# Rescheduling the gate accumulation, the Strassen left-operand preparation and the mLSTM numerator steps in the fused hybrid-layer kernel

A Trainium2 kernel in Tile, reviewed for correctness before it was run.

## The reference

~~~python
import math
import jax, jax.numpy as jnp
from jax import lax
import numpy as np
D_MODEL = 1024
BATCH = 1
SEQ = 256
DEPTH = 1
ATT_HEADS = 8
ATT_HEAD_DIM = D_MODEL // ATT_HEADS
ATT_WIDTH = ATT_HEADS * ATT_HEAD_DIM
MOBA_BLOCK = 256
MOBA_TOPK = 3
Q_CHUNK = 16
REL_BUCKETS = 32
REL_MAX_DIST = 128
ML_HEADS = 4
ML_HEAD_DIM = D_MODEL // ML_HEADS
ML_WIDTH = ML_HEADS * ML_HEAD_DIM
ML_CHUNK = 64
CONV_WIDTH = 4
EPS = 1e-6
NEG_INF = -1e30
SPLIT = [ATT_WIDTH] * 4 + [ML_WIDTH] * 5 + [ML_HEADS, ML_HEADS] + [D_MODEL, D_MODEL]
D_IN = sum(SPLIT)
SPLIT_IDX = tuple(int(i) for i in np.cumsum(SPLIT)[:-1])
kernel_name = 'moba_mlstm_gated_hybrid'
def _rmsnorm(x, w):
    xf = x.astype(jnp.float32)
    y = xf * lax.rsqrt(jnp.mean(xf * xf, axis=-1, keepdims=True) + EPS)
    return (y * w.astype(jnp.float32)).astype(x.dtype)
def _rel_bucket(dist):
    max_exact = REL_BUCKETS // 2
    n = jnp.maximum(dist, 0)
    nf = jnp.maximum(n, 1).astype(jnp.float32)
    large = max_exact + (jnp.log(nf / max_exact) / math.log(REL_MAX_DIST / max_exact)
                         * (REL_BUCKETS - max_exact)).astype(jnp.int32)
    large = jnp.minimum(large, REL_BUCKETS - 1)
    return jnp.where(n < max_exact, n, large)
def _moba_attention(q, k, v, rel_bias):
    B, H, S, d = q.shape
    nb = -(-S // MOBA_BLOCK)
    s_pad = nb * MOBA_BLOCK
    topk = min(MOBA_TOPK, nb)
    pad = ((0, 0), (0, 0), (0, s_pad - S), (0, 0))
    kp = jnp.pad(k, pad)
    vp = jnp.pad(v, pad)
    k_blocks = kp.reshape(B, H, nb, MOBA_BLOCK, d)
    v_blocks = vp.reshape(B, H, nb, MOBA_BLOCK, d)
    k_mean = jnp.mean(k_blocks.astype(jnp.float32), axis=3)
    bias_hb = rel_bias.T.astype(jnp.float32)
    scale = d ** -0.5
    bi = jnp.arange(B)[:, None, None, None]
    hi = jnp.arange(H)[None, :, None, None]
    hi5 = jnp.arange(H)[None, :, None, None, None]
    blk_ids = jnp.arange(nb)
    offs = jnp.arange(MOBA_BLOCK)
    def chunk(start):
        qc = lax.dynamic_slice_in_dim(q, start, Q_CHUNK, axis=2).astype(jnp.float32)
        qpos = start + jnp.arange(Q_CHUNK)
        qblk = start // MOBA_BLOCK
        gate = jnp.einsum('bhqd,bhnd->bhqn', qc, k_mean)
        gate = jnp.where(blk_ids < qblk, gate, NEG_INF)
        _, idx = lax.top_k(gate, topk)
        sel_ok = idx < qblk
        k_sel = k_blocks[bi, hi, idx]
        v_sel = v_blocks[bi, hi, idx]
        kpos_sel = idx[..., None] * MOBA_BLOCK + offs
        bias_sel = bias_hb[hi5, _rel_bucket(qpos[:, None, None] - kpos_sel)]
        logit_sel = jnp.einsum('bhqd,bhqkjd->bhqkj', qc, k_sel) * scale + bias_sel
        logit_sel = jnp.where(sel_ok[..., None], logit_sel, NEG_INF)
        logit_sel = logit_sel.reshape(B, H, Q_CHUNK, topk * MOBA_BLOCK)
        own_start = qblk * MOBA_BLOCK
        k_own = lax.dynamic_slice_in_dim(kp, own_start, MOBA_BLOCK, axis=2)
        v_own = lax.dynamic_slice_in_dim(vp, own_start, MOBA_BLOCK, axis=2)
        dist_own = qpos[:, None] - (own_start + offs)[None, :]
        bias_own = bias_hb[:, _rel_bucket(dist_own)]
        logit_own = jnp.einsum('bhqd,bhjd->bhqj', qc, k_own) * scale + bias_own
        logit_own = jnp.where(dist_own >= 0, logit_own, NEG_INF)
        p = jax.nn.softmax(jnp.concatenate([logit_sel, logit_own], axis=-1), axis=-1)
        p_sel = p[..., :topk * MOBA_BLOCK].reshape(B, H, Q_CHUNK, topk, MOBA_BLOCK)
        p_own = p[..., topk * MOBA_BLOCK:]
        o = (jnp.einsum('bhqkj,bhqkjd->bhqd', p_sel, v_sel)
             + jnp.einsum('bhqj,bhjd->bhqd', p_own, v_own))
        return o.astype(q.dtype)
    starts = jnp.arange(S // Q_CHUNK) * Q_CHUNK
    out = lax.map(chunk, starts)
    return jnp.moveaxis(out, 0, 2).reshape(B, H, S, d)
def _causal_dwconv(u, w, b):
    y = lax.conv_general_dilated(u, w[:, None, :].astype(u.dtype), (1,), [(CONV_WIDTH - 1, 0)],
                                 dimension_numbers=('NWC', 'WIO', 'NWC'),
                                 feature_group_count=u.shape[-1])
    return y + b.astype(u.dtype)
def _mlstm_chunkwise(q, k, v, ig, fg):
    B, NH, S, dh = q.shape
    L = ML_CHUNK
    nc = S // L
    def to_chunks(t):
        return jnp.moveaxis(t.reshape((B, NH, nc, L) + t.shape[3:]), 2, 0)
    logf = jax.nn.log_sigmoid(fg)
    causal = jnp.tril(jnp.ones((L, L), dtype=bool))
    def step(carry, xs):
        C, n, m = carry
        qc, kc, vc, igc, lfc = xs
        b = jnp.cumsum(lfc, axis=-1)
        log_d = jnp.where(causal, b[..., :, None] - b[..., None, :] + igc[..., None, :], -jnp.inf)
        m_t = jnp.maximum(b + m[..., None], jnp.max(log_d, axis=-1))
        d_mat = jnp.exp(log_d - m_t[..., None])
        inter = jnp.exp(b + m[..., None] - m_t)
        s = jnp.einsum('bhtd,bhsd->bhts', qc, kc) * d_mat
        num = (inter[..., None] * jnp.einsum('bhtd,bhde->bhte', qc, C)
               + jnp.einsum('bhts,bhse->bhte', s, vc))
        den = inter * jnp.einsum('bhtd,bhd->bht', qc, n) + jnp.sum(s, axis=-1)
        h = num / jnp.maximum(jnp.abs(den), jnp.exp(-m_t))[..., None]
        b_last = b[..., -1]
        w_log = b_last[..., None] - b + igc
        m_new = jnp.maximum(b_last + m, jnp.max(w_log, axis=-1))
        decay = jnp.exp(b_last + m - m_new)
        w_s = jnp.exp(w_log - m_new[..., None])
        C_new = decay[..., None, None] * C + jnp.einsum('bhs,bhsd,bhse->bhde', w_s, kc, vc)
        n_new = decay[..., None] * n + jnp.einsum('bhs,bhsd->bhd', w_s, kc)
        return (C_new, n_new, m_new), h
    init = (jnp.zeros((B, NH, dh, dh), jnp.float32),
            jnp.zeros((B, NH, dh), jnp.float32),
            jnp.zeros((B, NH), jnp.float32))
    _, hs = lax.scan(step, init, (to_chunks(q), to_chunks(k), to_chunks(v),
                                  to_chunks(ig), to_chunks(logf)))
    return jnp.moveaxis(hs, 0, 2).reshape(B, NH, S, dh)
def _hybrid_layer(x, c, w_ada, b_ada, norm_w, w_in, q_norm_w, k_norm_w, rel_bias, conv_w, conv_b,
                  b_igate, b_fgate, ml_norm_w, w_att_proj, w_ml_proj, w_out):
    B, S, _ = x.shape
    f32 = jnp.float32
    ada = c @ w_ada + b_ada
    shift, scale, gate = jnp.split(ada[:, None, :], 3, axis=-1)
    h = _rmsnorm(x, norm_w) * (1 + scale) + shift
    (qa, ka, va, za, qm, km, vm, zm, om, ig, fg, ga, gm) = jnp.split(h @ w_in, SPLIT_IDX, axis=-1)
    def heads(t, nh):
        return t.reshape(B, S, nh, -1).transpose(0, 2, 1, 3)
    def merge(t):
        return t.transpose(0, 2, 1, 3).reshape(B, S, -1)
    qa = _rmsnorm(heads(qa, ATT_HEADS), q_norm_w)
    ka = _rmsnorm(heads(ka, ATT_HEADS), k_norm_w)
    ya = merge(_moba_attention(qa, ka, heads(va, ATT_HEADS), rel_bias))
    ya = (ya * jax.nn.silu(za)) @ w_att_proj
    qk = jax.nn.silu(_causal_dwconv(jnp.concatenate([qm, km], axis=-1), conv_w, conv_b))
    qm, km = jnp.split(qk, 2, axis=-1)
    hm = _mlstm_chunkwise(heads(qm, ML_HEADS).astype(f32),
                          heads(km, ML_HEADS).astype(f32) * (ML_HEAD_DIM ** -0.5),
                          heads(vm, ML_HEADS).astype(f32),
                          (ig + b_igate).astype(f32).transpose(0, 2, 1),
                          (fg + b_fgate).astype(f32).transpose(0, 2, 1))
    hm = jax.nn.sigmoid(heads(om, ML_HEADS).astype(f32)) * hm
    hm = _rmsnorm(hm, ml_norm_w.reshape(ML_HEADS, 1, ML_HEAD_DIM))
    ym = (merge(hm).astype(x.dtype) * jax.nn.silu(zm)) @ w_ml_proj
    y = jax.nn.sigmoid(ga) * ya + jax.nn.sigmoid(gm) * ym
    return x + gate * (y @ w_out)
def setup_inputs(seed: int = 0) -> dict:
    key = jax.random.key(seed)
    ks = jax.random.split(key, 18)
    f32 = jnp.float32
    def nrm(k, shape, s):
        return jax.random.normal(k, shape, f32) * s
    D = D_MODEL
    return {
        'x': nrm(ks[0], (BATCH, SEQ, D), 1.0),
        'c': nrm(ks[1], (BATCH, D), 1.0),
        'w_ada': nrm(ks[2], (DEPTH, D, 3 * D), 0.5 * D ** -0.5),
        'b_ada': nrm(ks[3], (DEPTH, 3 * D), 0.02),
        'norm_w': 1.0 + nrm(ks[4], (DEPTH, D), 0.02),
        'w_in': nrm(ks[5], (DEPTH, D, D_IN), D ** -0.5),
        'q_norm_w': 1.0 + nrm(ks[6], (DEPTH, ATT_HEAD_DIM), 0.02),
        'k_norm_w': 1.0 + nrm(ks[7], (DEPTH, ATT_HEAD_DIM), 0.02),
        'rel_bias': nrm(ks[8], (REL_BUCKETS, ATT_HEADS), 0.5),
        'conv_w': nrm(ks[9], (DEPTH, CONV_WIDTH, 2 * ML_WIDTH), CONV_WIDTH ** -0.5),
        'conv_b': nrm(ks[10], (DEPTH, 2 * ML_WIDTH), 0.02),
        'b_igate': nrm(ks[11], (DEPTH, ML_HEADS), 0.1),
        'b_fgate': jnp.linspace(3.0, 6.0, ML_HEADS, dtype=f32)[None, :] + nrm(ks[12], (DEPTH, ML_HEADS), 0.1),
        'ml_norm_w': 1.0 + nrm(ks[13], (DEPTH, ML_WIDTH), 0.02),
        'w_att_proj': nrm(ks[14], (DEPTH, ATT_WIDTH, D), ATT_WIDTH ** -0.5),
        'w_ml_proj': nrm(ks[15], (DEPTH, ML_WIDTH, D), ML_WIDTH ** -0.5),
        'w_out': nrm(ks[16], (DEPTH, D, D), D ** -0.5),
    }
def reference(x, c, w_ada, b_ada, norm_w, w_in, q_norm_w, k_norm_w, rel_bias, conv_w, conv_b,
              b_igate, b_fgate, ml_norm_w, w_att_proj, w_ml_proj, w_out):
    for l in range(DEPTH):
        x = _hybrid_layer(x, c, w_ada[l], b_ada[l], norm_w[l], w_in[l], q_norm_w[l], k_norm_w[l],
                          rel_bias, conv_w[l], conv_b[l], b_igate[l], b_fgate[l], ml_norm_w[l],
                          w_att_proj[l], w_ml_proj[l], w_out[l])
    return x
_drawn_inputs = setup_inputs
def setup_inputs(seed=0):
    import zlib
    import numpy as np
    out = dict(_drawn_inputs(seed))
    spreads = {}
    factors = {'b_ada': 3.751,
     'norm_w': 8.0,
     'q_norm_w': 8.0,
     'k_norm_w': 8.0,
     'rel_bias': 2.821,
     'conv_b': 8.0,
     'b_igate': 8.0,
     'ml_norm_w': 8.0}
    for name, (base, spread) in spreads.items():
        noise = np.random.default_rng([zlib.crc32(name.encode()), seed]).standard_normal(out[name].shape)
        drawn = base * np.exp(spread * noise) if base else spread * noise
        out[name] = __import__('jax').numpy.asarray(drawn.astype(out[name].dtype))
    for name, factor in factors.items():
        out[name] = (out[name] * factor).astype(out[name].dtype)
    return out
~~~

## The kernel before

This version passed the check below.

Parts that the change does not touch are left out, as marked.

~~~python
import math
from contextlib import ExitStack
import concourse.bass as bass
import concourse.tile as tile
from concourse import mybir
from concourse._compat import with_exitstack
from concourse.masks import make_identity
F32 = mybir.dt.float32
F32R = mybir.dt.float32r
AF = mybir.ActivationFunctionType
OP = mybir.AluOpType
AX = mybir.AxisListType
D = 1024
S = 256
KT = 8
AH, AD = 8, 128
MH, MD = 4, 256
EPS = 1e-6
NEG = -1e30
BUCKETS = 32
RING, WS_AT = 1152, 80
COL = dict(qa=0, ka=1024, va=2048, za=3072, qm=4096, km=5120, vm=6144, zm=7168, om=8192,
           ig=9216, fg=9220, ga=9224, gm=10248)
D_IN = 11272
P_NW, P_SH, P_SC, P_GT, NPRM = 0, 8, 16, 24, 32
P_CB, P_CW, P_ML, P_QN, P_KN, P_G, NPRM2 = 0, 16, 80, 88, 89, 90, 91
P1_LOADS = "A0 W0 A1 W1 A2 W2 A3 W3 A4 W4 A5 W5 A6 W6 A7 W7".split()
P1_STEPS = ("R0 R1 R2 R3 K5 T0 t0 T1 T2 C0 w0 U0 H0 G0 B0 P0 x0 z0 y0 t2 B1 t1 L1 c1 a1 w1 k1 v0 Q0 q0 n0 T3 m0 "
            + "".join(f"b{k} i{k} U{k} j{k} G{k} x{k} " + ("t3 " if k == 2 else "") + f"L2 c{k + 1} z{k} y{k} a{k + 1} "
                      f"w{k + 1} k{k + 1} v{k} e{k} " for k in range(1, 7))
            + "b7 i7 U7 j7 G7 x7 z7 y7 v7 P7 Q7 q7 N7 M7").split()
WARM = 1
KX = 248
NR = 1536 + KX + 8
def rel_bucket_starts():
    first, ratio = BUCKETS // 2, math.log(128 / (BUCKETS // 2))
    out = []
    for dist in range(S):
        if dist < first:
            out.append(dist)
        else:
            out.append(min(first + int(math.log(dist / first) / ratio * (BUCKETS - first) + 1e-9),
                           BUCKETS - 1))
    return out
@with_exitstack
def tile_hybrid(ctx: ExitStack, tc: tile.TileContext, x, c, params, params2, rel_t, w_row, ada_mod, ada_gate,
                w_in, w_att_proj, w_ml_proj, w_out, out):
    nc = tc.nc
    PS = bass.MemoryType.PSUM
# ... lines 50 to 55 left out
    consts = ctx.enter_context(tc.tile_pool(name="consts", bufs=1))
    rawp = ctx.enter_context(tc.tile_pool(name="rawp", bufs=6))
    dram = ctx.enter_context(tc.tile_pool(name="dram", bufs=1, space=bass.MemoryType.DRAM))
    ctx.enter_context(tc.manual_schedule())
    ident = consts.tile([128, 128], F32, name="ident")
    ones = consts.tile([128, 128], F32, name="ones")
    prm = consts.tile([128, NPRM], F32, name="prm")
    prm2 = consts.tile([128, NPRM2], F32, name="prm2")
    relT = consts.tile([AH, BUCKETS], F32, name="relT")
    rvec = consts.tile([AH, 384], F32, name="rvec")
    hTh = consts.tile([128, KT, S], F32R, name="hTh")
    hTl = consts.tile([128, KT, S], F32R, name="hTl")
    Ab = consts.tile([128, KT], F32, name="Ab")
    Bb = consts.tile([128, KT], F32, name="Bb")
    b1 = consts.tile([128, KT], F32, name="b1")
    mhalf = consts.tile([128, 16], F32, name="mhalf")
    qns = consts.tile([128, 1], F32, name="qns")
    ssx = consts.tile([128, 2], F32, name="ssx")
    rsx = consts.tile([128, 2], F32, name="rsx")
    rvd = dram.tile([32, AH, 384], F32, name="rvd")
    bgt = prm2[:36, P_G:P_G + 1]
    p1 = ExitStack()
    ph = p1.enter_context(tc.tile_pool(name="ph1", bufs=1, reuse_waits="tile"))
    pp = p1.enter_context(tc.tile_pool(name="ps1", bufs=1, space=PS))
    xt = ph.tile([128, 2, D], F32, name="xt")
    xnT = ph.tile([128, KT, S], F32, name="xnT")
# ... lines 82 to 92 left out
    def load_ada(k):
        t = ph.tile([128, 2, D], F32, name="adat", bufs=4)
# ... lines 95 to 97 left out
    def load_row(k):
        t = rawp.tile([128, 2048], F32, name="raw")
        for c0, c1 in ((0, 512), (512, NR)) if k < 4 else ((0, NR),):
            nc.sync.dma_start(t[:, c0:c1], w_row[k, :, c0:c1])
        wrow[k] = t
# ... lines 103 to 107 left out
    def modulation_sum(k, s):
        if s:
            sums[k] = ph.tile([128, 2], F32, name="sums", bufs=2)
# ... lines 111 to 117 left out
    def modulate(k, parts="ij"):
# ... lines 119 to 123 left out
        hf[k] = ph.tile([128, S], F32, name="hf", bufs=2)
# ... lines 125 to 127 left out
    def split_hi(k, c0, c1, copy=nc.scalar.copy):
        if k not in wsp:
            wsp[k] = (ph.tile([128, NR], F32R, name="wrh", bufs=3), ph.tile([128, NR], F32R, name="wrl", bufs=3))
# ... lines 131 to 135 left out
    def mm_row(k, ch, passes=(0, 1, 2)):
        h, l = wsp[k]
        n = 512 if ch < 3 else NR - 1536
        cs = slice(ch * 512, ch * 512 + n)
        ops = ((hTh, h), (hTl, h), (hTh, l)) if ch else ((hTh, h), (hTh, l), (hTl, h))
        for i in passes:
            a, b = ops[i]
# ... lines 143 to 147 left out
    def next_loads(n):
        while n and lp[0] < len(P1_LOADS):
            (load_ada if P1_LOADS[lp[0]][0] == "A" else load_row)(int(P1_LOADS[lp[0]][1]))
            lp[0] += 1
            n -= 1
    next_loads(4)
    diag = ph.tile([128, 2, 128], F32, name="diag")
    sq = ph.tile([128, 2, D], F32, name="sq")
    cb = ph.tile([128, D], F32, name="cb")
    pp.tile([128, 512], F32, name="aux1")
    pp.tile([128, 1024], F32, name="pm1")
    pp.tile([128, 512], F32, name="pg")
    pw = pp.tile([128, 2, 512], F32, name="warm", tag="pm0")
# ... lines 161 to 164 left out
    pc = [pp.tile([128, 512], F32, name="pc0", tag="pg"), pp.tile([128, D], F32, name="pc1", tag="pm2")]
# ... lines 166 to 180 left out
    def x_transposes(kp):
        pa = pp.tile([128, 2, 256], F32, name="xps", tag=("pm1", "aux1", "pg", "aux1")[kp])
# ... lines 183 to 192 left out
    def open_banks(last):
        if last:
            pm[3] = pp.tile([128, 2, NR - 1536], F32, name="pg")
        for i in () if last else (0, 1, 2):
            pm[i] = pp.tile([128, 2, 512], F32, name=f"pm{i}", tag=f"pm{i}")
# ... lines 198 to 211 left out
    for step in P1_STEPS:
# ... lines 213 to 215 left out
        else:
            dict(C=modulation, H=modulate, R=rel_prep, K=keep_clock, T=x_transposes, t=x_copy, B=open_banks,
                 w=lambda k: split_hi(k, 0, 512), x=lambda k: split_hi(k, 512, 1024), y=lambda k: split_hi(k, 1024, NR),
                 U=lambda k: split_low(k, nc.vector, 0, 512), z=lambda k: split_low(k, nc.vector, 512, 1024),
# ... lines 220 to 222 left out
                 P=lambda k: mm_row(k, 0), Q=lambda k: mm_row(k, 1, (0, 1)), q=lambda k: mm_row(k, 1, (2,)),
                 N=lambda k: mm_row(k, 2), M=lambda k: mm_row(k, 3),
# ... lines 225 to 228 left out
    STRASSEN = ('zm', 'om')
    def seg(kind, src, c0, name, stat=None):
        if name in STRASSEN:
            chunks.append(dict(kind="str", src=src, c0=c0, half=0, n=512, name=name, stat=stat))
            return
# ... lines 234 to 237 left out
    seg("ws", win, COL["za"], "za")
    seg("ws", win, COL["qm"], "qm")
    seg("ws", win, COL["km"], "km")
    seg("ws", watt, 0, "att", "ya")
    seg("tok", win, COL["zm"], "zm")
    seg("tok", win, COL["vm"], "vm")
    seg("tok", win, COL["om"], "om")
    seg("ws", win, COL["ga"], "ga")
    seg("ws", win, COL["gm"], "gm")
    seg("ws", wml, 0, "ml", "ym")
    seg("tok", wout, 0, "out", "y")
    NCH = len(chunks)
    C, step0, owner = {}, [], []
    for i, ch in enumerate(chunks):
        C[ch["name"], ch["half"]] = i
        step0.append(len(owner))
        owner.extend([i] * (14 if ch["kind"] == "str" else 4))
    NG = len(owner)
    for nm in STRASSEN:
        C[nm, 1] = C[nm, 0]
    def start(name, half=0):
        return step0[C[name, half]]
    def done(name, half):
        return step0[C[name, half]] + (14 if name in STRASSEN else 4)
    loads = []
    raw_of = {}
# ... lines 264 to 267 left out
    def raw_tile():
        return rawp.tile([128, 2048], F32, name="raw")
# ... lines 270 to 290 left out
    NSINGLE = 3
    GSEG = ("gm", "gm", "ml", "ml")
    gate_loads = []
    blocks = {}
    for i, ch in enumerate(chunks):
        if i < NSINGLE:
            for q in range(2):
# ... lines 298 to 305 left out
        elif ch["half"] == 0:
            for _ in range(GSEG.count(ch["name"])):
                gate_loads.append(add_load(mk_pair(ada_gate, 0, len(gate_loads))))
            for kp in range(4):
# ... lines 310 to 325 left out
    hl = ctx.enter_context(tc.tile_pool(name="hl", bufs=1, reuse_waits="tile"))
    ps = ctx.enter_context(tc.tile_pool(name="ps", bufs=1, space=PS, reuse_waits="tile"))
    SL = {}
    FREE = {'s2': 112, 's1': 96, 's4': 48}
    def free(tag):
        if tag in FREE:
            hl.tile([128, FREE.pop(tag)], F32, name="free_" + tag, bufs=1)
    def slot(tag, shape, dt, name):
        free(tag)
        return hl.tile(shape, dt, name=name, tag=tag, bufs=1)
    def aux(shape):
        return ps.tile(shape, F32, name="aux", bufs=4)
    whl = {}
    HB = 5
    pool_lo = set()
    for nm in ("qm", "km"):
        for hf in range(2):
            pool_lo.update((done(nm, hf) + 3, done(nm, hf) + 4))
    def split(g, between=()):
        ch = chunks[owner[g]]
        if ch["kind"] == "str":
            j = g - step0[owner[g]]
            w = form(ch["name"], j // 2)[:, 2 * (j % 2):2 * (j % 2) + 2]
        else:
            li, ks, cs = raw_of[g]
            w = rawt[li][:, ks, cs]
        n = ch["n"]
        at0 = WS_AT if ch["kind"] == "ws" else 0
        h = hl.tile([128, RING], F32R, name="wh", bufs=HB)[:, at0:at0 + 1024].rearrange("p (k n) -> p k n", k=2)[:, :, 0:n]
        l = hl.tile([128, RING], F32R, name="wl", bufs=HB)[:, at0:at0 + 1024].rearrange("p (k n) -> p k n", k=2)[:, :, 0:n]
        nc.scalar.copy(h, w)
        for fn, a in between:
            fn(*a)
        e = nc.gpsimd if g in pool_lo else nc.vector
        e.tensor_tensor(l, w, h.bitcast(F32), op=OP.subtract)
        whl[g] = (h, l)
# ... lines 362 to 366 left out
    T = {}
    def block(name, r, h):
        return rawt[blocks[name, r, h]]
    def form(name, p):
        if p in (4, 5):
            return T["t1" if p == 4 else "t4", name]
        return block(name, *((0, 0), (0, 1), (1, 0), (0, 0), None, None, (1, 1))[p])
    def sum_forms(name, which, u):
        us = slice(2 * u, 2 * u + 2)
        if which in (1, 4) and u == 0:
            T[f"t{which}", name] = slot("bias" if which == 1 else "s3", [128, 4, 512], F32, f"t{which}")
        o, a, b = {1: ("t1", (0, 0), (0, 1)), 3: ((0, 1), (0, 1), (1, 1)), 2: ((0, 0), "t1", (1, 1)),
                   4: ("t4", (0, 0), (1, 0))}[which]
        o, a, b = ((T[i, name] if isinstance(i, str) else block(name, *i))[:, us] for i in (o, a, b))
        nc.vector.tensor_tensor(o, a, b, op=OP.add)
    def left_sums():
        Sh = hl.tile([128, 48 + 4 * 512], F32R, name="Sh")[:, 48:].rearrange("p (s k m) -> p s k m", s=4, k=4)
        Sl = hl.tile([128, 4 * 512], F32R, name="Sl").rearrange("p (s k m) -> p s k m", s=4, k=4)
# ... lines 385 to 393 left out
        T["Sh"], T["Sl"], T["lsum"] = Sh, Sl, r
    def left_split(i):
        nc.scalar.copy(T["Sh"][:, i], T["lsum"][:, i])
        nc.gpsimd.tensor_tensor(T["Sl"][:, i], T["lsum"][:, i], T["Sh"][:, i].bitcast(F32), op=OP.subtract)
# ... lines 398 to 403 left out
    def str_evac(ci, p):
        ch, (ba, bb) = chunks[ci], mmt[ci]
        put = PIECE[ch["name"]]
        if p == 0:
            T["pa"] = hl.tile([128, 2, 512], F32, name="pa", tag="scr", bufs=2)
# ... lines 409 to 413 left out
        elif p == 3:
            T["pu"] = hl.tile([128, 2, 512], F32, name="pu", tag="scr", bufs=2)
# ... lines 416 to 420 left out
        elif p == 5:
            nc.vector.tensor_tensor(T["pa"][:, 0], ba[:, 1], T["pu"][:, 0], op=OP.add)
            put(T["pa"][:, 0], 1, 0)
        else:
            nc.vector.tensor_tensor(T["pu"][:, 0], bb[:, 0], T["pu"][:, 0], op=OP.subtract)
            put(T["pu"][:, 0], 0, 1)
# ... lines 427 to 430 left out
    def put_om(v, t, h):
        if "om" not in T:
            T["om"] = slot("s2", [128, 2, D], F32, "omt")
        nc.scalar.activation(T["om"][:, t, h * 512:h * 512 + 512], v, AF.Sigmoid)
    def put_vm(v, t, h):
        if "vm" not in T:
# ... lines 437 to 443 left out
    PIECE = dict(zm=put_zm, om=put_om, vm=put_vm)
    def qk_evac(ps_t, which, half, c0=0, n=512):
        if which + "t" not in T:
            T[which + "t"] = slot("s0" if which == "q" else "s1", [128, 2, 2, 512], F32, which + "t")
            T[which + "T"] = slot("s2" if which == "q" else "s3", [128, AH, S], F32, which + "T")
        nc.scalar.copy(T[which + "t"][:, half, :, c0:c0 + n], ps_t[:, :, 0:n])
    def qk_ms(which, half):
        sqt = hl.tile([128, 2, 512], F32, name="sqt", tag="scr", bufs=2)
        nc.scalar.activation(sqt, T[which + "t"][:, half], AF.Square)
        ms = hl.tile([128, 8], F32, name="ms", bufs=4)
# ... lines 454 to 460 left out
    def qk_T(which, half):
        tok, dst = T[which + "t"], T[which + "T"]
        sc = qns if which == "q" else prm2[:, P_KN:P_KN + 1]
        for h0 in (4 * half, 4 * half + 2):
            pa = aux([128, 2, 256])
# ... lines 466 to 470 left out
    def bias_read():
        L = 384
# ... lines 473 to 479 left out
    def gates_evac():
        gt = hl.tile([128, 2, 2, 32], F32, name="gt")
# ... lines 482 to 484 left out
    def gates_0():
        G = slot("s6", [36, 8, S], F32, "G")
# ... lines 487 to 492 left out
    def gates_1():
        G = T["G"]
# ... lines 495 to 501 left out
    def gates_2():
        G = T["G"]
        nc.scalar.activation(G[f, 3], G[f, 2], AF.Ln)
    def gates_3():
        G = T["G"]
# ... lines 507 to 510 left out
    def gates_copy():
        G = T["G"]
        nc.scalar.copy(G[0:4, 1], G[f, 5])
    def gates_4():
        G = T["G"]
        nc.vector.tensor_tensor_scan(G[0:4, 3], G[0:4, 1], G[0:4, 2], 0.0, op0=OP.add, op1=OP.add)
        GE = hl.tile([36, S], F32, name="GE")
# ... lines 518 to 521 left out
    def gates_5():
        G = T["G"]
# ... lines 524 to 526 left out
        T["md"] = dram.tile([4, S], F32, name="md")
        nc.sync.dma_start(T["md"], G[0:4, 5])
    def gates_6():
        NM = hl.tile([128, MH, 384], F32, name="NM")
# ... lines 531 to 534 left out
    def gates_7():
        NM = T["NM"]
# ... lines 537 to 540 left out
    def gates_T():
# ... lines 542 to 544 left out
        gc = hl.tile([128, 2, 36], F32, name="gc")
        nc.vector.tensor_copy(gc, pa[:, :, 0:36])
        T["gc"] = gc
    def gates_D():
        DT = T["NM"]
# ... lines 550 to 552 left out
    def att_qk(h):
# ... lines 554 to 559 left out
        P = hl.tile([128, 384], F32, name="P", bufs=3)
        st = hl.tile([128, 4], F32, name="st", bufs=3)
# ... lines 562 to 576 left out
    def att_PT(h):
        P = T["P", h][0]
# ... lines 579 to 583 left out
    def att_av(h0):
# ... lines 585 to 595 left out
        yf = hl.tile([128, 2, 256], F32, name="yf", tag="scr", bufs=2)
# ... lines 597 to 600 left out
    def ev_va(pt, half):
        if half == 0:
            T["va"] = slot("s4", [128, 2, D], F32, "vat")
        nc.scalar.copy(T["va"][:, :, half * 512:half * 512 + 512], pt)
    def ev_za(pt, half):
        if half == 0:
            T["za"] = slot("s0", [128, AH, S], F32, "zat")
        nc.scalar.activation(T["za"][:, 4 * half:4 * half + 4], pt, AF.Silu)
    def conv(pt, half, nm, q):
        if nm not in T:
            T[nm] = slot("s3" if nm == "qm" else "s0", [128, KT, S], F32, nm + "T")
        base = (0 if nm == "qm" else 8) + 4 * half
        ii = (2 * q, 2 * q + 1)
        def col(r):
            return prm2[:, r:r + 1]
        for i in ii:
            nc.scalar.activation(T[nm][:, 4 * half + i], pt[:, i], AF.Identity, scale=col(P_CW + 48 + base + i),
                                 bias=col(P_CB + base + i))
        for j in (2, 1, 0):
            sh = 3 - j
            for i in ii:
                d = T[nm][:, 4 * half + i, sh:]
                nc.vector.scalar_tensor_tensor(d, pt[:, i, :S - sh], col(P_CW + 16 * j + base + i), d,
                                               op0=OP.mult, op1=OP.add)
    def conv_silu(half, nm, q):
        d = T[nm][:, 4 * half + 2 * q:4 * half + 2 * q + 2]
        nc.scalar.activation(d, d, AF.Silu)
    def ev_att(pt, half):
        if half == 0:
            T["att"] = slot("s4", [128, KT, S], F32, "attT")
        nc.scalar.copy(T["att"][:, 4 * half:4 * half + 4], pt)
    def ev_zm(pt, half):
        if half == 0:
            T["zm"] = slot("s1", [128, 2, D], F32, "zmt")
        nc.scalar.activation(T["zm"][:, :, half * 512:half * 512 + 512], pt, AF.Silu)
    def ev_vm(pt, half):
        if half == 0:
            T["vm"] = slot("s0", [128, 2, MH, MD + 2], F32R, "vaug")
            T["vml"] = slot("s6", [128, 2, MH, MD], F32R, "vml")
            nc.gpsimd.tensor_copy(T["vm"][:, :, :, MD:MD + 2],
                                  ones[:, 0:16].rearrange("p (t h n) -> p t h n", t=2, h=MH))
        v, hs = pt.rearrange("p t (h d) -> p t h d", d=MD), slice(2 * half, 2 * half + 2)
        nc.scalar.copy(T["vm"][:, :, hs, 0:MD], v)
        nc.vector.tensor_tensor(T["vml"][:, :, hs], v, T["vm"][:, :, hs, 0:MD].bitcast(F32), op=OP.subtract)
    def ev_om(pt, half):
        if half == 0:
            T["om"] = slot("s2", [128, 2, D], F32, "omt")
        nc.scalar.activation(T["om"][:, :, half * 512:half * 512 + 512], pt, AF.Sigmoid)
    def ev_ga(pt, half):
        if half == 0:
            T["ga"] = slot("s5", [128, KT, S], F32, "gat")
        v = T["ga"][:, 4 * half:4 * half + 4]
        nc.scalar.activation(v, pt, AF.Sigmoid)
        nc.gpsimd.tensor_tensor(v, v, T["att"][:, 4 * half:4 * half + 4], op=OP.mult)
    def ev_gm(pt, half):
        if half == 0:
            T["gm"] = slot("s1", [128, KT, S], F32, "gmt")
        nc.scalar.activation(T["gm"][:, 4 * half:4 * half + 4], pt, AF.Sigmoid)
    def ev_ml(pt, half):
        if half == 0:
            T["yh"], T["yl"] = hTh, hTl
        for q in range(2):
            ks = slice(4 * half + 2 * q, 4 * half + 2 * q + 2)
            yf = hl.tile([128, 2, 256], F32, name="yf", tag="scr", bufs=2)
            nc.vector.tensor_tensor(yf, pt[:, 2 * q:2 * q + 2], T["gm"][:, ks], op=OP.mult)
            nc.vector.tensor_tensor(yf, yf, T["ga"][:, ks], op=OP.add)
            nc.scalar.copy(T["yh"][:, ks], yf)
            nc.vector.tensor_tensor(T["yl"][:, ks], yf, T["yh"][:, ks].bitcast(F32), op=OP.subtract)
    def ml_scores(h):
        qm, km = T["qm"], T["km"]
        pa = aux([128, 384])
        for kt in range(2):
            ct = 2 * h + kt
            nc.tensor.matmul(pa[:, 0:256], km[:, ct, 0:128], qm[:, ct, :], start=kt == 0, stop=kt == 1)
        for kt in range(2):
            ct = 2 * h + kt
            nc.tensor.matmul(pa[:, 256:384], km[:, ct, 128:256], qm[:, ct, 128:256], start=kt == 0, stop=kt == 1)
        nc.vector.scalar_tensor_tensor(T["NM"][:, h], pa, MD ** -0.5, T["NM"][:, h], op0=OP.mult, op1=OP.mult)
        if "SDh" not in T:
            SD = slot("s5", [128, 2, MH, 384], F32R, "SD")
            T["SDh"], T["SDl"] = SD[:, 0], SD[:, 1]
        nc.scalar.copy(T["SDh"][:, h], T["NM"][:, h])
        nc.gpsimd.tensor_tensor(T["SDl"][:, h], T["NM"][:, h], T["SDh"][:, h].bitcast(F32), op=OP.subtract)
    def ml_num(h):
        SDh, SDl, vm, vml, so = T["SDh"], T["SDl"], T["vm"], T["vml"], T["om"]
        if "den" not in T:
            T["den"] = hl.tile([128, 2, MH], F32, name="den")
            T["ssq"] = hl.tile([128, 2, MH], F32, name="ssq")
        for t in range(2):
            pa = aux([128, MD + 2])
            for s in range(t + 1):
                cs = slice(256, 384) if s else slice(t * 128, t * 128 + 128)
                nc.tensor.matmul(pa, SDh[:, h, cs], vm[:, s, h, :], start=s == 0, stop=False)
                nc.tensor.matmul(pa[:, 0:MD], SDh[:, h, cs], vml[:, s, h, :], start=False, stop=False)
                nc.tensor.matmul(pa, SDl[:, h, cs], vm[:, s, h, :], start=False, stop=s == t)
            u = so[:, t, h * MD:(h + 1) * MD]
            nc.vector.tensor_tensor(u, pa[:, 0:MD], u, op=OP.mult)
            nc.scalar.activation(T["den"][:, t, h:h + 1], pa[:, MD:MD + 1], AF.Abs)
            sqm = hl.tile([128, MD], F32, name="sqm", bufs=2)
            nc.scalar.activation(sqm, u, AF.Square, accum_out=T["ssq"][:, t, h:h + 1])
    def ml_y(hp):
        hs = slice(2 * hp, 2 * hp + 2)
        so, sz = T["om"], T["zm"]
        em = T["gc"][:, :, 32 + 2 * hp:34 + 2 * hp]
        r = hl.tile([128, 2, 2], F32, name="r", bufs=2)
        f = hl.tile([128, 2, 2], F32, name="f", bufs=2)
        nc.vector.tensor_tensor(r, T["den"][:, :, hs], em, op=OP.max)
        nc.vector.reciprocal(r, r)
        nc.vector.tensor_tensor(f, T["ssq"][:, :, hs], r, op=OP.mult)
        nc.vector.tensor_tensor(f, f, r, op=OP.mult)
        nc.gpsimd.tensor_scalar(f, f, 1.0 / MD, EPS, op0=OP.mult, op1=OP.add)
        nc.gpsimd.tensor_tensor(f, f, mhalf[:, 0:4].rearrange("p (a b) -> p a b", a=2), op=OP.pow)
        nc.gpsimd.tensor_tensor(f, f, r, op=OP.mult)
        for t in range(2):
            for hh in range(2):
                h = 2 * hp + hh
                u = so[:, t, h * MD:(h + 1) * MD]
                nc.vector.scalar_tensor_tensor(u, u, f[:, t, hh:hh + 1], sz[:, t, h * MD:(h + 1) * MD],
                                               op0=OP.mult, op1=OP.mult)
    def ml_T(kp):
        if kp == 0:
            T["ymh"] = slot("s0", [128, KT, S], F32R, "ymh")
            T["yml"] = slot("s3", [128, KT, S], F32R, "yml")
        pa = aux([128, 2, 256])
        for kk in range(2):
            for t in range(2):
                k = 2 * kp + kk
                nc.tensor.transpose(pa[:, kk, t * 128:(t + 1) * 128], T["om"][:, t, k * 128:(k + 1) * 128], ident)
        for kk in range(2):
            k = 2 * kp + kk
            wcol = prm2[:, P_ML + k:P_ML + k + 1]
            nc.scalar.activation(T["ymh"][:, k], pa[:, kk], AF.Copy, scale=wcol)
            nc.vector.scalar_tensor_tensor(T["yml"][:, k], pa[:, kk], wcol, T["ymh"][:, k].bitcast(F32),
                                           op0=OP.mult, op1=OP.subtract)
    def gate_init():
        T["cb"] = slot("bias", [128, D], F32, "cbg")
        T["gcol"] = hl.tile([128, KT], F32, name="gcol")
        nc.scalar.dma_start(T["cb"], bass.AP(tensor=c.tensor, offset=c.offset, ap=[[0, 128], [1, D]]))
    def gate_acc(j):
        w = rawt[gate_loads[j // 2]][:, j % 2]
        nc.vector.tensor_tensor_reduce(w, w, T["cb"], 1.0, prm[:, P_GT + j:P_GT + j + 1], OP.mult, OP.add,
                                       T["gcol"][:, j:j + 1])
    def gate_write():
        T["gd"] = dram.tile([KT, 128], F32, name="gd")
        nc.sync.dma_start(T["gd"].rearrange("k p -> p k"), T["gcol"])
    def gate_read():
        gd = T["gd"]
        T["gateb"] = slot("s4", [128, D], F32, "gateb")
        nc.sync.dma_start(T["gateb"], bass.AP(tensor=gd.tensor, offset=gd.offset, ap=[[0, 128], [1, D]]))
    def load_x():
        t = raw_tile()
        T["x"] = t.rearrange("p (t d) -> p t d", t=2)
        nc.sync.dma_start(T["x"], x2)
    def ev_out(pt, c0, n, t):
        cs = slice(c0, c0 + n)
        o = hl.tile([128, n], F32, name="o", tag="scr", bufs=2)
        nc.vector.tensor_tensor(o, pt, T["gateb"][:, cs], op=OP.mult)
        nc.vector.tensor_tensor(o, o, T["x"][:, t, cs], op=OP.add)
        nc.sync.dma_start(o2[:, t, cs], o)
    EV = dict(va=ev_va, za=ev_za, att=ev_att,
              zm=ev_zm, vm=ev_vm, om=ev_om, ga=ev_ga, gm=ev_gm, ml=ev_ml)
    at(0, q_scale)
    at(0, qk_evac, pm[2], "k", 0)
    at(0, gates_evac)
    at(0, qk_evac, pm[3], "k", 1, 0, KX)
    at(1, qk_ms, "k", 0)
    at(1, qk_norm, "q", 0)
    at(2, qk_ms, "q", 1)
    at(3, qk_norm, "k", 0)
    at(3, qk_norm, "q", 1)
    at(0, bias_read)
    at(4, gates_0)
    at(6, qk_T, "q", 0)
    at(7, qk_T, "k", 0)
    at(8, qk_T, "q", 1)
    at(7, qk_norm, "k", 1)
    at(10, qk_T, "k", 1)
    for h in range(AH):
        between(10 + h, att_norm, h)
        between(9 + h, att_qk, h)
        at(11 + h, att_PT, h)
        at(9 + h, att_exp, h)
    for step, fn in ((5, gates_1), (8, gates_2), (10, gates_3), (12, gates_copy), (13, gates_4), (15, gates_5),
                     (17, gates_6), (17, gates_T), (18, gates_7), (21, gates_D)):
        at(step, fn)
    for nm in ("qm", "km"):
        for hf in range(2):
            s = done(nm, hf)
            for q in range(2):
                at(s + q, lambda i, *a: conv(mmt[i], *a), C[nm, hf], hf, nm, q)
                at(s + q + 1, conv_silu, hf, nm, q)
    for q in range(2):
        at(done("za", 0) + 1 + q, att_av, 2 * q)
        at(done("za", 1) + 1 + q, att_av, 4 + 2 * q)
    s = done("km", 0)
    at(s + 3, ml_scores, 0)
    at(s + 4, ml_scores, 1)
    s = done("km", 1)
    at(s + 3, ml_scores, 2)
    at(s + 4, ml_scores, 3)
    at(start("ga"), gate_init)
    gate_left = {}
    for q, nm in enumerate(GSEG):
        s = start(nm) - 4 + 2 * (q % 2)
        at(s, gate_acc, 2 * q)
        at(s + 1, gate_acc, 2 * q + 1)
        gate_left[s + 1] = gate_loads[q]
    at(start("ml"), gate_write)
    at(start("ml") + 2, gate_read)
    at(start("qm"), left_sums)
    for i, j in enumerate((2, 0, 3, 1)):
        at(start("qm") + 1 + i, left_split, j)
    for nm in STRASSEN:
        s = start(nm)
        for w, u, g in ((1, 0, -8), (1, 1, -7), (3, 0, -6), (3, 1, -5), (2, 0, -4), (2, 1, -3), (4, 0, -2), (4, 1, -1)):
            at(s + g, sum_forms, nm, w, u)
    for hp in range(2):
        s = done("om", hp) + (4 * hp if "om" in STRASSEN else 0)
        at(s + 1, ml_num, 2 * hp)
        at(s + 2, ml_num, 2 * hp + 1)
        at(s + 3, ml_y, hp)
        at(s + 7, ml_T, 2 * hp)
        at(s + 8, ml_T, 2 * hp + 1)
    A = HB - 1
    cons = {}
    for li, g in last_use.items():
        cons.setdefault(g, []).append(li)
    consumed = set()
    mmt = {}
    def pump():
        n = 0
        while n in consumed:
            n += 1
        issue(n + 6)
    ps.tile([128, 512], F32, name="aux", bufs=4)
    early = {1: [(qk_evac, (pm[0], "q", 0))], 3: [(qk_evac, (pm[1], "q", 1)), (qk_ms, ("q", 0))]}
    stat = dict(ya=("yah", "yal"), ym=("ymh", "yml"), y=("yh", "yl"))
    for g in range(A):
        split(g)
        for fn, a in early.get(g, []):
            fn(*a)
        consumed.update(li for li in cons.get(g, []) if li not in gate_loads)
    pump()
    for g in range(NG):
        ci = owner[g]
        kp = g - step0[ci]
        ch = chunks[ci]
        if ch["kind"] == "str" and kp and kp % 2 == 0:
            str_evac(ci, kp // 2 - 1)
        if g + A < NG:
            split(g + A, hooks_between.get(g, []))
            consumed.update(li for li in cons.get(g + A, []) if li not in gate_loads)
        if kp == 0:
            if ci > 0:
                pc = chunks[ci - 1]
                if pc["name"] == "ka":
                    qk_evac(mmt[ci - 1], "k", 1, KX, 512 - KX)
                    qk_ms("k", 1)
                elif pc["kind"] == "str":
                    str_evac(ci - 1, 6)
                elif pc["name"] in EV:
                    EV[pc["name"]](mmt[ci - 1], pc["half"])
                elif pc["name"] == "out":
                    for t in range(2):
                        ev_out(mmt[ci - 1][:, t], pc["half"] * 512, 512, t)
            sh = [128, 4, 256] if ch["kind"] == "ws" else [128, 2, 512]
            if ch["kind"] == "str":
                mmt[ci] = [ps.tile(sh, F32, name="mm", bufs=2) for _ in range(2)]
            elif ci < NCH - 1:
                mmt[ci] = ps.tile(sh, F32, name="mm", bufs=2)
        for fn, a in hooks.get(g, []):
            fn(*a)
        if g in gate_left:
            consumed.add(gate_left[g])
        pump()
        if g == NG - 8:
            load_x()
        sh_, sl_ = (hTh, hTl) if ch["stat"] is None else (T[stat[ch["stat"]][0]], T[stat[ch["stat"]][1]])
        wh, wl = whl[g]
        if ci == NCH - 1:
            continue
        if ch["kind"] == "str":
            p, ba, bb = kp // 2, *mmt[ci]
            o = (ba[:, 0], ba[:, 1], ba[:, 0], bb[:, 1], bb[:, 0], ba[:, 1], bb[:, 0])[p]
            for kk in range(2):
                k = 2 * (kp % 2) + kk
                a, b = left(p, k)
                nc.tensor.matmul(o, a, wh[:, kk], start=k == 0 and p in (0, 1, 3, 4), stop=False, skip_group_check=True)
                nc.tensor.matmul(o, a, wl[:, kk], start=False, stop=False, skip_group_check=True)
                nc.tensor.matmul(o, b, wh[:, kk], start=False, stop=k == 3, skip_group_check=True)
            continue
        for kk in range(2):
            k = 2 * kp + kk
            first, last = k == 0, k == KT - 1
            if ch["kind"] == "tok":
                for t in range(2):
                    a, b = sh_[:, k, t * 128:(t + 1) * 128], sl_[:, k, t * 128:(t + 1) * 128]
                    o = mmt[ci][:, t, 0:ch["n"]]
                    nc.tensor.matmul(o, a, wh[:, kk], start=first, stop=False)
                    nc.tensor.matmul(o, a, wl[:, kk], start=False, stop=False)
                    nc.tensor.matmul(o, b, wh[:, kk], start=False, stop=last)
            else:
                for i in range(4):
                    cs = slice(i * 128, (i + 1) * 128)
                    o = mmt[ci][:, i]
                    nc.tensor.matmul(o, wh[:, kk, cs], sh_[:, k], start=first and i % 2 == 0, stop=False,
                                     skip_group_check=True)
                    nc.tensor.matmul(o, wh[:, kk, cs], sl_[:, k], start=False, stop=False, skip_group_check=True)
                    nc.tensor.matmul(o, wl[:, kk, cs], sh_[:, k], start=False, stop=last and i % 2 == 1,
                                     skip_group_check=True)
    ci = NCH - 1
    for t, c0, n in ((0, 0, 512), (1, 0, 256), (1, 256, 256)):
        pt = ps.tile([128, n], F32, name="mm", bufs=2)
        for k in range(KT):
            wh, wl = whl[step0[ci] + k // 2]
            wh, wl = wh[:, k % 2, c0:c0 + n], wl[:, k % 2, c0:c0 + n]
            a, b = T["yh"][:, k, t * 128:(t + 1) * 128], T["yl"][:, k, t * 128:(t + 1) * 128]
            nc.tensor.matmul(pt, a, wh, start=k == 0, stop=False)
            nc.tensor.matmul(pt, a, wl, start=False, stop=False)
            nc.tensor.matmul(pt, b, wh, start=False, stop=k == KT - 1)
        ev_out(pt, 512 + c0, n, t)
_OUTS = [((1, 256, 1024), 'float32')]
def _lay_out(x, c, w_ada, b_ada, norm_w, w_in, q_norm_w, k_norm_w, rel_bias, conv_w, conv_b, b_igate, b_fgate,
             ml_norm_w, w_att_proj, w_ml_proj, w_out):
    import numpy as np
    params = np.zeros((128, NPRM), x.dtype)
    params2 = np.zeros((128, NPRM2), x.dtype)
    for p, col, a in ((params, P_NW, norm_w), (params, P_SH, b_ada), (params2, P_CB, conv_b),
                      (params2, P_ML, ml_norm_w), (params2, P_QN, q_norm_w), (params2, P_KN, k_norm_w),
                      (params2, P_CW, conv_w)):
        a = a.reshape(-1, 128).T
        p[:, col:col + a.shape[1]] = a
    params2[0:4, P_G] = b_igate[0]
    params2[32:36, P_G] = b_fgate[0]
    w_row = np.concatenate([w_in[0, :, :1536 + KX], w_in[0, :, COL["ig"]:COL["ig"] + 8]], axis=1).reshape(KT, 128, NR)
    ada_mod = w_ada[0, :, :2 * D].reshape(D, 2, KT, 128).transpose(2, 1, 3, 0)
    ada_gate = w_ada[0, :, 2 * D:].reshape(D, KT, 128).transpose(2, 1, 0)
    return dict(x=x, c=c.reshape(1, D), params=params, params2=params2, rel_t=rel_bias.T, w_row=w_row, ada_mod=ada_mod, ada_gate=ada_gate,
                w_in=w_in, w_att_proj=w_att_proj, w_ml_proj=w_ml_proj, w_out=w_out)
def kernel(**inputs):
    import numpy as _np
    import concourse.bacc as _bacc
    import concourse.tile as _tile
    from concourse import mybir as _mybir
    from concourse.bass_utils import run_bass_kernel_spmd as _run
    nc = _bacc.Bacc("TRN2", target_bir_lowering=False, num_devices=1, dynamic_dma_scratch_size=2048)
    arrays, args = {}, []
    for name, a in _lay_out(**{k: _np.asarray(v) for k, v in inputs.items()}).items():
        a = _np.ascontiguousarray(a)
        arrays[f"in_{name}_dram"] = a
        args.append(nc.dram_tensor(f"in_{name}_dram", a.shape, _mybir.dt.from_np(a.dtype), kind="ExternalInput").ap())
    for i, (shape, dtype) in enumerate(_OUTS):
        dt = _mybir.dt.from_np(_np.dtype(dtype))
        args.append(nc.dram_tensor(f"out_{i}_dram", shape, dt, kind="ExternalOutput").ap())
    with _tile.TileContext(nc) as tc:
        tile_hybrid(tc, *args)
    r = _run(nc, [arrays], core_ids=[0])
    return r.results[0]["out_0_dram"]
~~~

## The change

The change re-times work hooked onto the main matmul loop; no arithmetic is altered. The output-gate vector is accumulated and broadcast earlier, from the middle of the `ga` segment into `gm`. The left sums for the Strassen products start two steps earlier, and their hi/lo splits are spread four steps apart across the `qm` and `km` segments. The mLSTM numerator, normalisation and transpose steps move two steps later, so that they do not crowd the end of `om`.

~~~diff
--- before.py
+++ after.py
@@ -797,26 +797,26 @@
     at(s + 4, ml_scores, 1)
     s = done("km", 1)
     at(s + 3, ml_scores, 2)
     at(s + 4, ml_scores, 3)
-    at(start("ga"), gate_init)
+    at(start("ga") - 2, gate_init)
     gate_left = {}
-    for q, nm in enumerate(GSEG):
-        s = start(nm) - 4 + 2 * (q % 2)
+    for q in range(4):
+        s = start("ga") + 4 + 2 * q
         at(s, gate_acc, 2 * q)
         at(s + 1, gate_acc, 2 * q + 1)
         gate_left[s + 1] = gate_loads[q]
-    at(start("ml"), gate_write)
-    at(start("ml") + 2, gate_read)
-    at(start("qm"), left_sums)
+    at(start("gm") + 4, gate_write)
+    at(start("gm") + 6, gate_read)
+    at(start("qm") - 2, left_sums)
     for i, j in enumerate((2, 0, 3, 1)):
-        at(start("qm") + 1 + i, left_split, j)
+        at(start("qm") + 2 + 4 * i, left_split, j)
     for nm in STRASSEN:
         s = start(nm)
         for w, u, g in ((1, 0, -8), (1, 1, -7), (3, 0, -6), (3, 1, -5), (2, 0, -4), (2, 1, -3), (4, 0, -2), (4, 1, -1)):
             at(s + g, sum_forms, nm, w, u)
     for hp in range(2):
-        s = done("om", hp) + (4 * hp if "om" in STRASSEN else 0)
+        s = done("om", hp) + (2 + 4 * hp if "om" in STRASSEN else 0)
         at(s + 1, ml_num, 2 * hp)
         at(s + 2, ml_num, 2 * hp + 1)
         at(s + 3, ml_y, hp)
         at(s + 7, ml_T, 2 * hp)
~~~

## The check

The check is the build for the chip, then a run in the instruction-level simulator with its race detector on. The run must end, and the outputs must be finite and agree with the reference within bounds. The ways it can end:

A. it passes
B. a data race: two accesses to the same memory (SBUF, PSUM or DRAM) that nothing orders, a PSUM bank conflict among them
C. a semaphore race: a wait that different increments can meet, or an increment or clear that is not ordered with a wait and can change what the wait sees
D. deadlock or hang: instructions wait on each other for ever, whether the build finds the cycle, the simulator stops, or the run times out
E. NaN or inf turns up in an output or on the way
F. wrong values: finite, but they differ from the reference by more than the check allows
G. a read of memory that was never written or still holds another tile's data, or an access out of bounds
H. the build refuses the kernel: no space, an operand or instruction that the hardware rules do not allow, or a check of the builder such as low-precision accumulation
I. the chip stops the program with an error

## The review, before the run

Steps are counted from G = `start("ga")`, which equals `done("om", 0)`. Then ga1 starts at G+4, gm at G+8, ml at G+16. `tc.manual_schedule()` is taken to keep each engine in code order.

**Gate loads: safe.** `gate_acc` now runs at G+4..G+11. Let L be the first ga load; the list continues gate0, gate1, gm×4, gate2, gate3. ga is consumed by G+3, so `issue(n + 6)` has reached gm's last load. Consuming gate0 at G+5 issues gate2, used at G+8. Consuming gate1 at G+7 issues gate3, used at G+10. `rawt` therefore has both entries in time.

**`cb` in slot "bias": safe.** The earlier tile there is om's `t1`, last read by the split of product 4, made at G-9. `gate_init` is at G-2.

**`gate_write`/`gate_read`: safe.** They run at G+12 and G+14, after `gate_acc(7)` at G+11. Slot s4 held `att`, last read by `ev_ga` half 1 at G+8.

**`left_sums`/`left_split`: probably safe.** The last split is at `start("qm") + 14`, ten steps before zm. The slot of `lsum` lies in left-out lines, so some doubt remains.

**`ymh`/`yml`: safe.** `ml_T(0)` at G+9 follows `ml_num(3)` at G+8, the last reader of `vm` in s0. `ml_T(3)` at G+14 precedes ml.

**Slot s5 deserves the least trust.** `SD = slot("s5", ...)` holds SDh and SDl, read on TensorE by every `ml_num`. `T["ga"] = slot("s5", ...)` takes the same single buffer in `ev_ga` half 0. That call is emitted at G+4, ahead of that step's hooks. Its sigmoid is the first write of `gat`, so ScalarE waits there until SD is released, after the matmuls of `ml_num(3)`.

Before the change, `ml_num(0..3)` ran at G+1, G+2, G+5 and G+6. Heads 2 and 3 were already emitted after `ev_ga`, so ScalarE already stalled for TensorE. It worked because each `ml_num` takes two `aux` PSUM tiles from `bufs=4`. Heads 0 and 1 had their `AF.Abs` reads queued on ScalarE before the stalled sigmoid. All four buffers came back, exactly enough for heads 2 and 3.

Now `s = done("om", hp) + (2 + 4 * hp ...)` puts the calls at G+3, G+4, G+7 and G+8. Head 1, at G+4, is a hook and follows `ev_ga` in ScalarE order:

- Head 0 takes a0 and a1. Its ScalarE and VectorE reads come before the stall, so they are released.
- Head 1 takes a2 and a3. Its `nc.scalar.activation(T["den"]..., AF.Abs)` is queued behind the sigmoid, so they stay held.
- Head 2 takes a0 and a1 again.
- Head 3 needs a2 and a3.

The cycle is closed. The sigmoid into `gat` waits for SD's release. SD's release waits for head 3's matmuls. Head 3 waits for head 1's `aux` tiles. Those wait for head 1's Abs, which is behind the sigmoid on ScalarE.

Another buffer choice does not help. Head 2's tiles also need an Abs on ScalarE. VectorE stalls as well at `ml_y(0)`, emitted at G+5, because it reads head 1's `den`. Six `aux` tiles are needed across the stall and four exist. PSUM has no spare bank: four `aux` banks and two two-bank `mm` tiles fill the eight banks that the Trainium skill's PSUM page gives.

TensorE does reach that point, since the `wh` pieces up to step G+8 were split before `ev_ga`. The weight ring is therefore not what stops it first.

**Numerics, layouts, dtypes:** unchanged. A data race on s5 is unlikely, because the release covers all accessors; the parent version already relied on that.

Chances: A 12%, B 2%, C 1%, D 78%, E 1%, F 2%, G 2%, H 1%, I 1%.

Forecast: D.

## The result

The version deadlocked.

~~~text
DeadlockException: Deadlock detected!
Tile gat_2839 (needed by I-2840, InstActivation from kernel.py::653) is waiting for a slot of tag 's5' of pool 'hl' (bufs=1); all of that tag's slots are held by SD_1891.
Tile raw_2905 (needed by I-2906, InstDMACopy from kernel.py::282) is waiting for a slot of tag 'raw' (without tag= or offset=, a tile's tag is its name) of pool 'rawp' (bufs=6); all of that tag's slots are held by raw_2634, raw_2636, raw_2698, raw_2728, raw_2758, raw_2809.
Tile aux_3018 (needed by I-3019, InstMatmult from kernel.py::693) is waiting for a slot of tag 'aux' (without tag= or offset=, a tile's tag is its name) of pool 'ps' (bufs=4); all of that tag's slots are held by aux_2844, aux_2852, aux_2965, aux_2973.
If the tiles on a line above must be live at the same time, raise bufs= for their tag or give some of them another tag.
  line 955, in kernel: with _tile.TileContext(nc) as tc:
~~~

## The repair

A later version passed the same check. Against the failing version:

~~~diff
--- before.py
+++ after.py
@@ -809,19 +809,25 @@
     at(start("gm") + 6, gate_read)
     at(start("qm") - 2, left_sums)
     for i, j in enumerate((2, 0, 3, 1)):
         at(start("qm") + 2 + 4 * i, left_split, j)
     for nm in STRASSEN:
         s = start(nm)
         for w, u, g in ((1, 0, -8), (1, 1, -7), (3, 0, -6), (3, 1, -5), (2, 0, -4), (2, 1, -3), (4, 0, -2), (4, 1, -1)):
             at(s + g, sum_forms, nm, w, u)
     for hp in range(2):
-        s = done("om", hp) + (2 + 4 * hp if "om" in STRASSEN else 0)
+        s = done("om", hp)
+        if "om" in STRASSEN:
+            for i in range(2):
+                at(s + 1 + hp + max(hp, i), ml_num, 2 * hp + i)
+                at(s + 8 + 4 * hp, ml_T, 2 * hp + i)
+            at(s + 3 + 2 * hp, ml_y, hp)
+            continue
         at(s + 1, ml_num, 2 * hp)
         at(s + 2, ml_num, 2 * hp + 1)
         at(s + 3, ml_y, hp)
         at(s + 7, ml_T, 2 * hp)
         at(s + 8, ml_T, 2 * hp + 1)
     A = HB - 1
     cons = {}
     for li, g in last_use.items():
         cons.setdefault(g, []).append(li)
~~~

## Why

Steps are counted from G = `start("ga")`, which is also `done("om", 0)` and, since `C[nm, 1] = C[nm, 0]`, `done("om", 1)`.

**The fault.** The cause is `s = done("om", hp) + (2 + 4 * hp if "om" in STRASSEN else 0)`. It moves `ml_num` for heads 0 to 3 from G+1, G+2, G+5, G+6 to G+3, G+4, G+7, G+8.

**Code order.** The holder comes first: `SD = slot("s5", ...)` is made in `ml_scores(0)`, back in the `km` segment. The waiter comes next: `T["ga"] = slot("s5", ...)` in `ev_ga` half 0 is emitted at G+4, before that step's hooks. SD's last readers come after the waiter: the matmuls of `ml_num(3)` at G+8. So the sigmoid into `gat` stands on ScalarE until TensorE reaches G+8.

**Why TensorE cannot get there.** Each `ml_num` takes two `aux` tiles of four. Each tile is read by a `nc.scalar.activation(..., AF.Abs)`. Head 0's reads precede the sigmoid, so its tiles come back. Heads 1 and 2 are emitted behind the sigmoid and hold two tiles each. Head 3 finds none: `gat` waits for SD, SD for head 3's matmuls, head 3 for `aux`, and `aux` for the Abs reads behind the sigmoid.

**The message.** No other `aux` request visible above lies between `ev_ga` half 0 and `ml_num(3)`. The holders named in the message, in order, are therefore:
- `aux_2844` and `aux_2852`: head 1;
- `aux_2965` and `aux_2973`: head 2;
- `aux_3018`, the waiter: the first tile of head 3.

The gap of 8 in each pair fits one `t == 0` body: a tile, three matmuls, a multiply, Abs, the `sqm` tile and Square.

The `raw_2905` line is a consequence. From `aux_2852`, head 1's `t == 1` body ends at 2862, and 24 `ga` matmuls run to 2886. At G+5 come the split (4), `gate_acc(1)` (1) and `ml_y(0)` (13), ending at 2904. So 2905 is the load pumped at G+5. VectorE has stopped in that step's split, whose subtract needs a `nc.scalar.copy` queued behind the sigmoid. `gate_acc(1)`, which reads `gate_loads[0]`, is behind it. This count assumes that the left-out code adds no numbers in between.

**The repair.** `at(s + 1 + hp + max(hp, i), ml_num, 2 * hp + i)` puts the heads at G+1, G+2, G+3 and G+3. Every reader of SD, and every Abs that returns an `aux` tile, now precedes the sigmoid. That is a cure, not silence: the wait runs only backwards in code order.

The `ml_y` line (G+3, G+5) and the `ml_T` line (G+8, G+12) follow the new times. Nothing in the cycle needs those exact steps. The gate and left-operand lines of the change are kept unchanged in the version that passed, so they do not by themselves cause the deadlock.

**Not settled.** Restoring only `4 * hp` while keeping the other moves should also build: heads 2 and 3 would need exactly four tiles, as in the parent. Not run. The argument takes each engine to keep code order under `tc.manual_schedule()`. The message fits that but does not state it.

## On a chip

The build stops here, so no program reaches a chip. If the same waits were issued as semaphores, the chip would hang: the Trainium skill's PSUM page says that ScalarE's queue is strict FIFO and that matmuls start in program order, so the Abs reads could not pass the sigmoid. This rests on that page and the code; not run.

## The review in hindsight

The review was right. The deciding step was placing `ev_ga` ahead of the hooks of its own step, "Head 1, at G+4, is a hook and follows `ev_ga` in ScalarE order", and then counting "Six `aux` tiles are needed across the stall and four exist". It also worked out why the parent passed with heads 2 and 3 already behind the stall, so the count separated the two versions. By the count above, the tool names the same holders and the same waiter.

One detail is imperfect. "VectorE stalls as well at `ml_y(0)`" places the stop too late. The split at G+5 comes earlier in that step, and its subtract on VectorE already needs a ScalarE copy queued behind the sigmoid.

For the same reason "**Gate loads: safe**" followed only the issue order. Its verdict stands, since the version that passed keeps those lines, but it does not mention that `gate_acc(1)` is behind that subtract, which keeps a `raw` slot and produces the second line of the message. That line is a consequence of the cycle, not a second fault.

## What to carry to other kernels

When a hook moves past the point where a single-buffered slot is taken over, list every access to the old tile that is emitted after the new tile's first write. Where `tc.manual_schedule()` keeps that engine in code order, the engine doing that write is stalled until the last such access is done. Count each other tag whose slots are returned by work queued behind the stall, on that engine or on one that in turn waits for it: the parent needed four `aux` tiles across it and built, while this version needed six and did not. Placing all the old tile's accesses before the takeover removes the need for this count at this slot; other takeovers still need their own.
